# A change to a kernel

A Trainium2 kernel in Tile for eight cores. Each change is traced through the code before it is run; then its result is given, and at the end why.

## The inputs

From the reference program:

~~~python
D_MODEL = 1024
BATCH = 1
SEQ = 1024
DEPTH = 1
GRID_W = 64
CTX_LEN = 256
MIX_W = D_MODEL
F_GROUPS = 4
F_DIM = D_MODEL // 8
FOURIER_W = F_GROUPS * F_DIM
GDN_HEADS = 4
GDN_DK = D_MODEL // 8
GDN_DV = D_MODEL // 8
QK_W = GDN_HEADS * GDN_DK
V_W = GDN_HEADS * GDN_DV
IN_W = FOURIER_W + 2 * QK_W + 2 * V_W + 4 * GDN_HEADS
SHORT_CONV = 3
CHUNK = 64
D_FF = ((8 * D_MODEL // 3 + 127) // 128) * 128
EPS = 1e-6
kernel_name = "hybrid_fourier_gdn_convglu_dit"
_drawn_inputs = setup_float32
def setup_float32(seed: int = 0) -> dict:
    key = jax.random.key(0)
    ks = jax.random.split(key, 20)
    f32 = jnp.float32
    def nrm(k, shape, s):
        return jax.random.normal(k, shape, f32) * s
    L = DEPTH
    x = nrm(ks[0], (BATCH, SEQ, D_MODEL), 1.0)
    c = nrm(ks[1], (BATCH, D_MODEL), 1.0)
    ctx = nrm(ks[2], (BATCH, CTX_LEN, D_MODEL), 1.0)
    c_ctx = nrm(ks[3], (D_MODEL,), 1.0)
    w_ada = nrm(ks[4], (L, D_MODEL, 6 * D_MODEL), 0.5 * D_MODEL ** -0.5)
    b_ada = nrm(ks[5], (L, 6 * D_MODEL), 0.02)
    g_pre_mix = 1.0 + nrm(ks[6], (L, D_MODEL), 0.1)
    g_post_mix = 1.0 + nrm(ks[7], (L, D_MODEL), 0.1)
    g_pre_ffn = 1.0 + nrm(ks[8], (L, D_MODEL), 0.1)
    g_post_ffn = 1.0 + nrm(ks[9], (L, D_MODEL), 0.1)
    w_in = nrm(ks[10], (L, D_MODEL, IN_W), D_MODEL ** -0.5)
    w_qkv_conv = nrm(ks[11], (L, SHORT_CONV, 2 * QK_W + V_W), SHORT_CONV ** -0.5)
    a_log = jnp.log(jax.random.uniform(ks[12], (L, 2, GDN_HEADS), f32, minval=1.0, maxval=16.0))
    dt = jnp.exp(jax.random.uniform(ks[13], (L, 2, GDN_HEADS), f32,
                                    minval=math.log(1e-3), maxval=math.log(1e-1)))
    dt_bias = dt + jnp.log(-jnp.expm1(-dt))
    g_gdn = 1.0 + nrm(ks[14], (L, GDN_DV), 0.1)
    w_fourier = nrm(ks[15], (L, F_GROUPS, F_DIM, F_DIM), F_DIM ** -0.5)
    w_out = nrm(ks[16], (L, MIX_W, D_MODEL), MIX_W ** -0.5)
    w_up = nrm(ks[17], (L, D_MODEL, 2 * D_FF), D_MODEL ** -0.5)
    w_dwc = nrm(ks[18], (L, 3, 3, D_FF), 1.0 / 3.0)
    w_down = nrm(ks[19], (L, D_FF, D_MODEL), D_FF ** -0.5)
    return {"x": x, "c": c, "ctx": ctx, "c_ctx": c_ctx, "w_ada": w_ada, "b_ada": b_ada,
            "g_pre_mix": g_pre_mix, "g_post_mix": g_post_mix, "g_pre_ffn": g_pre_ffn,
            "g_post_ffn": g_post_ffn, "w_in": w_in, "w_qkv_conv": w_qkv_conv, "a_log": a_log,
            "dt_bias": dt_bias, "g_gdn": g_gdn, "w_fourier": w_fourier, "w_out": w_out,
            "w_up": w_up, "w_dwc": w_dwc, "w_down": w_down}
def setup_float32(seed=0):
    import zlib
    import numpy as np
    out = dict(_drawn_inputs(seed))
    spreads = {}
    factors = {'ctx': 19.384, 'c_ctx': 21.404, 'g_gdn': 2.798}
    for name, (base, spread) in spreads.items():
        noise = np.random.default_rng([zlib.crc32(name.encode()), seed]).standard_normal(out[name].shape)
        drawn = base * np.exp(spread * noise) if base else spread * noise
        out[name] = __import__('jax').numpy.asarray(drawn.astype(out[name].dtype))
    for name, factor in factors.items():
        out[name] = (out[name] * factor).astype(out[name].dtype)
    return out
def setup_inputs():
    return {k: jnp.asarray(v).astype(jnp.bfloat16) for k, v in setup_float32(0).items()}
~~~

## The kernel

This version passes the check below. Parts that the changes do not touch are left out, as marked.

~~~python
import numpy as np
import ml_dtypes
from concourse import mybir
import concourse.bass as bass
BF = mybir.dt.bfloat16
F32 = mybir.dt.float32
ACT = mybir.ActivationFunctionType
ALU = mybir.AluOpType
G = [list(range(8))]
NC = 10
CT = (128, 128, 96)
LEVELS = (2, 4, 8, 16, 32, 64)
# ... lines 13 to 22 left out
    ident = np.eye(128)
    anti = ident[::-1]
    perm = np.zeros((8, 128, 257))
# ... lines 26 to 28 left out
        perm[r, r, 256] = 1
# ... lines 30 to 37 left out
    maskadd = np.concatenate([np.where(q >= j, 0, big), np.where(q > j, 0, big)], axis=1)
# ... lines 39 to 43 left out
    cbf = np.concatenate([anti, cc, maskadd, m1] + lv, axis=1)
    sel = np.zeros((32, 10, 128), np.float32)
    for c in range(10):
        sel[[c, 10 + c, 20 + c], c] = 1
    triu = (j <= q).astype(np.float32)
    cf = np.concatenate([triu, np.ones((128, 128))], axis=1).astype(np.float32)
    return _bf(perm), _bf(cs.reshape(8, 128, 8 * 256)), _bf(cbf), np.ascontiguousarray(cf), _bf(sel.reshape(32, 1280))
def kernel(tc, ins, outs):
    nc = tc.nc
    pid = nc.partition_id()
    hh = pid // 2
    dd = pid % 2
    out = outs[0]
    x, ctx, w_in = ins["x"], ins["ctx"], ins["w_in"]
    perm_np, cs_np, cbf_np, cf_np, sel_np = _constants()
    perm_d = nc.inline_tensor(perm_np, name="perm_c")
    cs_d = nc.inline_tensor(cs_np, name="cs_c")
    cbf_d = nc.inline_tensor(cbf_np, name="cbf_c")
    cf_d = nc.inline_tensor(cf_np, name="cf_c")
    sel_d = nc.inline_tensor(sel_np, name="sel_c")
    mm = nc.tensor.matmul
    V, S, P = nc.vector, nc.scalar, nc.gpsimd
    ld = nc.sync.dma_start
    def T(pool, shape, dt=BF, name=None, tag="", bufs=None, offset=None):
        kw = {} if offset is None else {"offset": offset}
        return pool.tile(shape, dt, name=name, tag=tag or name, bufs=bufs, **kw)
    with tc.sbuf_pool(name="cp", bufs=1) as cp, tc.sbuf_pool(name="xp", bufs=1) as xp, \
            tc.sbuf_pool(name="hp", bufs=1) as hp, tc.sbuf_pool(name="wp", bufs=1) as wp, \
            tc.psum_pool(name="pp", bufs=8) as pp:
        def ps(name="ps"):
            return pp.tile([128, 512], F32, name=name, tag="ps")
        mod1 = T(cp, [128, 4], F32, "mod1")
        mod1_all = T(cp, [128, 8, 4], F32, "mod1_all")
# ... lines 77 to 81 left out
        u_all = T(cp, [128, 8, 512], BF, "u_all")
        osend = T(cp, [128, 8, 128], BF, "osend")
# ... lines 84 to 89 left out
        perm, ident = permt[:, 0:128], permt[:, 128:256]
        cbf = T(cp, [128, cbf_np.shape[1]], BF, "cbf")
        cf = T(cp, [128, 256], F32, "cf")
        sel = T(cp, [32, 10, 128], BF, "sel")
        anti = cbf[:, 0:128]
        ccos, csin = cbf[:, 128:256], cbf[:, 256:384]
        maskadd = cbf[:, 384:640]
        m1 = cbf[:, 640:768]
        lvm = [cbf[:, 768 + 64 * k:832 + 64 * k] for k in range(6)]
        triu, onesf = cf[:, 0:128], cf[:, 128:256]
        onesb = T(cp, [128, 128], BF, "onesb")
        sm = T(cp, [128, 16], F32, "sm")
# ... lines 102 to 104 left out
        mhalf, eps = sm[:, 0:1], sm[:, 1:2]
        with tc.collective(replica_groups=G, shared_outs=[t[:] for t in [mod1_all, modc_all, mod2_all, u_all, orecv] + h2_all], sems=12) as cc:
            sems = list(cc.sems)
            def allgather(dst, src):
                sem = sems.pop()
                n = cc.remote_dma_broadcast_einops(dst, src, remote_sem=sem, repeat="R p f -> S p R f")
                cc.wait_inc(sem, n, acquire=[dst])
            def alltoall(dst, src):
                sem = sems.pop()
                n = cc.remote_dma_broadcast_einops(dst, src, remote_sem=sem, rearrange="R p S f -> S p R f")
                cc.wait_inc(sem, n, acquire=[dst])
            c2r = T(cp, [128, 2, 8], BF, "c2r")
# ... lines 117 to 119 left out
            wada1 = T(cp, [128, 8, 256], BF, "wada1")
            ld(out=wada1[:], in_=ins["w_ada"][0][:, bass.ds(pid * 256, 256)].rearrange("(p k) n -> p k n", p=128))
            ld(out=permt[:], in_=perm_d[bass.ds(pid, 1)].rearrange("o p f -> (o p) f"))
            brow = T(cp, [24, 2, 128], BF, "brow")
            S.dma_start(out=brow[0:16, 0, :], in_=ins["b_ada"][0][0:2048].rearrange("(t p) -> t p", p=128))
            S.dma_start(out=brow[16:24, 0, :], in_=ins["g_pre_mix"][0].rearrange("(t p) -> t p", p=128))
            xt = [T(xp, [128, 1024], BF, f"xt{c}", offset=2048 * c) for c in range(NC)]
            def ldx(c):
                src, n, i = (ctx, 2, c) if c < 2 else (x, 8, c - 2)
                ld(out=xt[c][:], in_=src[0][bass.ds((dd * (n - 1 - 2 * i) + i) * 128, 128), :])
            wqkv = T(wp, [128, 8, 3, 128], BF, "wqkv", offset=0)
            for c in range(4):
                ldx(c)
            wab = T(cp, [128, 8, 2], BF, "wab")
            for t in range(2):
                P.dma_start(out=wab[:, :, t:t + 1], in_=w_in[0][:, bass.ds(dd * 4 + hh + (2560 + 8 * t), 1)].rearrange("(k p) n -> p k n", p=128))
            cw = T(cp, [128, 3, 3], BF, "cw")
            for j in range(3):
                P.dma_start(out=cw[:, :, j:j + 1], in_=ins["w_qkv_conv"][0][bass.ds(dd * (2 - 2 * j) + j, 1)].rearrange("o (t g p) -> p t (o g)", p=128, g=4)[:, :, bass.ds(hh, 1)])
            al = T(cp, [1, 2], BF, "al")
            P.dma_start(out=al[:, 0:1], in_=ins["a_log"][0])
# ... lines 141 to 191 stand in the diff
            ss = T(cp, [128, 16], F32, "ss")
            rs = T(cp, [128, 16], F32, "rs")
            junk = T(cp, [128, 1024], BF, "junk")
# ... lines 195 to 200 stand in the diff
            def sumsq(src, col, act):
                if act:
# ... lines 203 to 387 stand in the diff
            UW = T(cp, [128, NC, 2, 128], BF, "UW", tag="sq")
            Xl = [T(hp, [128, NC, 128], BF, f"X{i}", offset=2560 * i) for i in range(6)]
            MT = T(hp, [128, NC, 128], BF, "MT", offset=15360)
            RT = T(hp, [128, NC, 128], BF, "RT", offset=17920)
            TT = T(cp, [128, NC, 128], BF, "TT", tag="hTo")
            Tm = T(cp, [128, NC, 128], BF, "Tm")
# ... lines 394 to 417 stand in the diff
                if c < NC - 1:
                    pst = ps("pst")
                    mm(pst[:, 0:128], GA[:, c, 0, :], UW[:, c, 0, :], start=True, stop=c == 0)
                    if c:
                        mm(pst[:, 0:128], MT[:, c, :], Sp[:], start=False, stop=True)
                    Sn = T(cp, [128, 128], BF, "Sn", bufs=3)
                    V.tensor_copy(Sn[:], pst[:, 0:128])
                    state[0] = Sn
                if c >= 2:
                    po = ps("po")
# ... lines 428 to 434 stand in the diff
                    return t[:, b0:b0 + nb, :].rearrange("p c (b o s) -> p c b o s", o=2, s=s)[:, :, :, h, :]
                def col1(t, c, s, h):
                    return t[:, b0 + c, :].rearrange("p (b o s) -> p b o s", o=2, s=s)[:, :, h, :]
# ... lines 438 to 469 left out
                for c in range(b0, b0 + nb):
                    puw = ps("puw")
                    mm(puw[:, 0:256], TT[:, c, :], F[:, c, :, :], start=True, stop=True)
                    S.copy(UW[:, c, :, :], puw[:, 0:256].rearrange("p (a b) -> p a b", a=2))
                    yield
# ... lines 475 to 481 stand in the diff
                        scan(done[0])
                        done[0] += 1
                    yield
            yTf = T(cp, [128, 4, 128], BF, "yTf")
            yTd = T(cp, [128, 4, 128], BF, "yTd")
            bc = T(cp, [128, 2, 1024], BF, "bc")
            A2 = T(cp, [128, 8], F32, "A2")
# ... lines 489 to 506 stand in the diff
                m2 = T(cp, [2, 256], F32, "m2")
                V.tensor_tensor(m2[:], pm2[0:2, 0:256], b2[:], op=ALU.add)
                pgt = ps("pgt")
                mm(pgt[0:2, 0:256], permt[0:8, 256:257].broadcast_to([8, 2]), g8[:], start=True, stop=True)
# ... lines 511 to 533 stand in the diff
                V.scalar_tensor_tensor(A2[:], A2[:], 1.0, bcol[:, 1, 16:24], op0=ALU.add, op1=ALU.mult)
                yield
                for r in range(4):
                    pbc = ps("pbc")
                    mm(pbc[:], onesb[0:1, :], mod2_all[0:1, 2 * r:2 * r + 2, :], start=True, stop=True)
# ... lines 539 to 559 left out
            for n in range(2):
                for k in range(4):
                    mm(pys[n][:], yTf[:, k, :], wout[k][:, n * 512:(n + 1) * 512], start=k == 0, stop=False)
            po2 = ps("po2")
            ov = orecv[:].rearrange("p (h d) e -> p h d e", d=2)
            mm(po2[:], ident, ov[:, :, 0, :], start=True, stop=False)
            mm(po2[:], anti, ov[:, :, 1, :], start=False, stop=True)
            oss = T(cp, [128, 8], F32, "oss")
            osb = T(cp, [128, 512], BF, "osb", tag="u_my")
            for h in range(4):
                sl = slice(h * 128, (h + 1) * 128)
                if h % 2 == 0:
                    S.activation(junk[:, sl], po2[:, sl], ACT.Square, accum_out=oss[:, h:h + 1])
                else:
                    V.tensor_tensor(osb[:, sl], po2[:, sl], zs[:, sl], op=ALU.mult)
            for h in (1, 3, 0, 2):
                sl = slice(h * 128, (h + 1) * 128)
                if h % 2 == 1:
                    S.activation(junk[:, sl], po2[:, sl], ACT.Square, accum_out=oss[:, h:h + 1])
                else:
                    V.tensor_tensor(osb[:, sl], po2[:, sl], zs[:, sl], op=ALU.mult)
# ... lines 581 to 587 stand in the diff
                    S.activation(Po[:], ident, ACT.Copy, scale=oss[:, 4 + h:5 + h])
                mm(pot[:, h * 128:(h + 1) * 128], osb[:, h * 128:(h + 1) * 128], Po[:], start=True, stop=True)
            S.copy(yTd[:, 0:2, :], pot[:, 0:256].rearrange("p (h t) -> p h t", h=2))
            V.tensor_copy(yTd[:, 2:4, :], pot[:, 256:512].rearrange("p (h t) -> p h t", h=2))
            x2 = T(cp, [128, 1024], F32, "x2", tag="kq")
# ... lines 593 to 616 left out
            for hf in range(2):
                pt = ps("pt")
# ... lines 619 to 687 left out
~~~

## The check

Each version is built for the chip and then run in the instruction-level simulator with its race detector on. The run must end, and the outputs must be finite and agree with the reference within bounds. A version can fail by a data race, a semaphore race, a deadlock, NaN or inf, wrong values, a read of memory that it has not written, or a refusal by the build. The simulator fills memory that was never written with NaN and refuses most reads of bytes that still belong to an earlier tile. Tile gives a tile its slot at its first write; tiles of one tag take their slots in the order in which the code first writes them, while other ready work may be reordered; a deadlock over slots is found when the kernel is built. The race detector takes semaphore waits and drains, with what follows from them, as order. Queue order serves between TensorE's matmuls and transposes, except in the row-tile case below; on another engine it does not order a compute instruction's write after an earlier compute instruction's read, whatever the distance. It also counts as data races, when nothing orders them, two engines on one PSUM bank and 32-partition quadrant, reads included; two matmuls from different row tiles of one tiling mode into one bank and quadrant; and two Pool instructions in which different Q7 cores both read or both write the same 16 partitions, the cores being counted from each operand's start partition. A wait on an engine's compute instruction covers its earlier compute instructions. Most reads of SBUF or PSUM bytes last written under another tensor's name are refused, padding included.

## Change 1, to the kernel above

~~~diff
--- before.py
+++ after.py
@@ -141,51 +141,36 @@
             P.dma_start(out=al[:, 1:2], in_=ins["dt_bias"][0])
             ce = T(cp, [128, 2, 8], F32, "ce")
             c2 = T(cp, [128, 8, 2], BF, "c2")
-            S.activation(ce[:], c2r[:], ACT.Exp, scale=-1.0)
-            V.tensor_scalar(ce[:], ce[:], 1.0, None, op0=ALU.add)
-            V.reciprocal(ce[:], ce[:])
-            V.tensor_tensor(c2[:].rearrange("p k s -> p s k"), c2r[:], ce[:], op=ALU.mult)
-            pm = ps("pm")
-            for j in range(2):
-                for k in range(8):
-                    mm(pm[:, 2 * j:2 * j + 2], wada1[:, k, j * 128:(j + 1) * 128], c2[:, k, :], start=k == 0, stop=k == 7)
-            V.tensor_copy(mod1[:], pm[:, 0:4])
-            allgather(mod1_all[:], mod1[:])
-            V.tensor_copy(wqkv[0:1, 0, 0, 0:1], mod1[0:1, 0:1])
-            for t in range(3):
-                ld(out=wqkv[:, :, t, :], in_=w_in[0][:, bass.ds(hh * 128 + 512 * (t + 1), 128)].rearrange("(k p) n -> p k n", p=128))
-            for c in range(4, NC):
-                ldx(c)
-            ld(out=cf[:], in_=cf_d[:])
-            ld(out=cbf[:], in_=cbf_d[:])
             xo = T(cp, [128, 1024], BF, "xo")
-            ld(out=xo[:], in_=x[0][bass.ds(pid * 128, 128), :])
             wu = T(wp, [128, 8, 512], BF, "wu", offset=18432)
-            ld(out=wu[:], in_=w_in[0][:, 0:512].rearrange("(k p) n -> p k n", p=128))
             wz = T(wp, [128, 8, 512], BF, "wz", offset=26624)
-            ld(out=wz[:], in_=w_in[0][:, 2048:2560].rearrange("(k p) n -> p k n", p=128))
-            ld(out=sel[:], in_=sel_d[:].rearrange("p (c t) -> p c t", c=10))
-            wadac = T(wp, [128, 8, 256], BF, "wadac", offset=43008)
-            ld(out=wadac[:], in_=ins["w_ada"][0][:, bass.ds(pid * 256 + 3072, 256)].rearrange("(p k) n -> p k n", p=128))
             cst = T(cp, [128, 8, 256], BF, "cst")
-            ld(out=cst[:], in_=cs_d[bass.ds(pid, 1)].rearrange("o p (r n) -> (o p) r n", r=8))
             wf = T(cp, [128, 4, 128], BF, "wf")
-            ld(out=wf[:], in_=ins["w_fourier"][0].rearrange("g m d -> m g d"))
-            ld(out=brow[0:16, 1, :], in_=ins["b_ada"][0][3072:5120].rearrange("(t p) -> t p", p=128))
-            ld(out=brow[16:24, 1, :], in_=ins["g_pre_ffn"][0].rearrange("(t p) -> t p", p=128))
             g8 = T(cp, [8, 256], BF, "g8")
-            ld(out=g8[0:4, :], in_=ins["g_post_mix"][0].rearrange("(t n) -> t n", t=4))
-            ld(out=g8[4:8, :], in_=ins["g_post_ffn"][0].rearrange("(t n) -> t n", t=4))
             b2 = T(cp, [2, 256], BF, "b2")
-            ld(out=b2[:], in_=ins["b_ada"][0:1, bass.ds((pid // 4) * 2048 + pid * 256 + 2048, 256)].broadcast_to([2, 256]))
             gg = T(cp, [128, 128], BF, "gg")
-            ld(out=gg[:], in_=ins["g_gdn"][0:1, :].broadcast_to([128, 128]))
             dwr = T(cp, [9, 352], BF, "dwr")
-            ld(out=dwr[:], in_=ins["w_dwc"][0].rearrange("a b n -> (a b) n"))
+            def more_loads():
+                for t in range(3):
+                    ld(out=wqkv[:, :, t, :], in_=w_in[0][:, bass.ds(hh * 128 + 512 * (t + 1), 128)].rearrange("(k p) n -> p k n", p=128))
+                for c in range(4, NC):
+                    ldx(c)
+                ld(out=cf[:], in_=cf_d[:])
+                ld(out=cbf[:], in_=cbf_d[:])
+                ld(out=xo[:], in_=x[0][bass.ds(pid * 128, 128), :])
+                ld(out=wu[:], in_=w_in[0][:, 0:512].rearrange("(k p) n -> p k n", p=128))
+                ld(out=wz[:], in_=w_in[0][:, 2048:2560].rearrange("(k p) n -> p k n", p=128))
+                ld(out=sel[:], in_=sel_d[:].rearrange("p (c t) -> p c t", c=10))
+                ld(out=cst[:], in_=cs_d[bass.ds(pid, 1)].rearrange("o p (r n) -> (o p) r n", r=8))
+                ld(out=wf[:], in_=ins["w_fourier"][0].rearrange("g m d -> m g d"))
+                ld(out=brow[0:16, 1, :], in_=ins["b_ada"][0][3072:5120].rearrange("(t p) -> t p", p=128))
+                ld(out=brow[16:24, 1, :], in_=ins["g_pre_ffn"][0].rearrange("(t p) -> t p", p=128))
+                ld(out=g8[0:4, :], in_=ins["g_post_mix"][0].rearrange("(t n) -> t n", t=4))
+                ld(out=g8[4:8, :], in_=ins["g_post_ffn"][0].rearrange("(t n) -> t n", t=4))
+                ld(out=b2[:], in_=ins["b_ada"][0:1, bass.ds((pid // 4) * 2048 + pid * 256 + 2048, 256)].broadcast_to([2, 256]))
+                ld(out=gg[:], in_=ins["g_gdn"][0:1, :].broadcast_to([128, 128]))
+                ld(out=dwr[:], in_=ins["w_dwc"][0].rearrange("a b n -> (a b) n"))
             bcol = T(cp, [128, 2, 24], F32, "bcol")
-            pb = ps("pb")
-            mm(pb[:, 0:24], brow[:, 0, :], ident[0:24, 0:24], start=True, stop=True)
-            V.tensor_copy(bcol[:, 0, :], pb[:, 0:24])
             A1 = T(cp, [128, 8, 2], F32, "A1")
             B1 = T(cp, [128, 8, 2], F32, "B1")
             B1b = T(cp, [128, 8, 2], BF, "B1b")
@@ -195,6 +180,17 @@
             junk2 = T(cp, [128, 1024], BF, "junk2")
             hT = T(hp, [128, 8, NC * 128], BF, "hT", offset=0)
             hTo = T(cp, [128, 8, 128], BF, "hTo")
+            ws = [T(wp, [128, 8, 384], BF, f"ws{s}", offset=6144 * (s + 1)) for s in range(2)]
+            wabs = T(cp, [128, 2, 8, 2], BF, "wabs")
+            bias = T(cp, [128, 12], F32, "bias")
+            nega = T(cp, [128, 1], F32, "nega")
+            rawp = T(wp, [128, 3, 1284], BF, "rawp", offset=34816)
+            cdg = T(cp, [128, 9, 128], BF, "cdg", tag="QD")
+            cwf = T(cp, [128, 3, 3], F32, "cwf")
+            kq = T(cp, [128, NC, 2, 128], BF, "kq")
+            vT = T(cp, [128, NC, 128], BF, "vT")
+            ET = T(wp, [128, NC, 256], BF, "ET", offset=43008)
+            chunks = ((0, 256, 1), (256, 512, 259), (768, 512, 771))
             def rstd(dst, src, n, w):
                 V.tensor_scalar(dst, src, 1.0 / n, 1e-6, op0=ALU.mult, op1=ALU.add)
                 P.tensor_tensor(dst, dst, mhalf.broadcast_to([128, w]), op=ALU.pow)
@@ -203,185 +199,262 @@
                     S.activation(junk[:], src, ACT.Square, accum_out=ss[:, col:col + 1])
                 else:
                     V.scalar_tensor_tensor(junk2[:], src, 1.0, src, op0=ALU.mult, op1=ALU.mult, accum_out=ss[:, col:col + 1])
-            def norm_pair(c):
-                sumsq(xt[c][:], c, True)
-                sumsq(xt[c + 1][:], c + 1, False)
+            def rst(c):
                 rstd(rs[:, c:c + 2], ss[:, c:c + 2], 1024, 2)
-                for e in (c, c + 1):
-                    Pd = T(cp, [128, 128], BF, "Pd", bufs=3)
-                    V.tensor_scalar(Pd[:], perm, rs[:, e:e + 1], None, op0=ALU.mult)
-                    for k0 in (0, 4):
-                        pt = ps("pt")
-                        for k in range(4):
-                            mm(pt[:, k * 128:(k + 1) * 128], xt[e][:, (k0 + k) * 128:(k0 + k + 1) * 128], Pd[:], start=True, stop=True)
-                        dst = hT[:, k0:k0 + 4, e * 128:(e + 1) * 128]
-                        srcv = pt[:].rearrange("p (k t) -> p k t", k=4)
-                        (V.tensor_copy if k0 == 0 else S.copy)(dst, srcv)
-            norm_pair(0)
-            m1v = mod1_all[:].rearrange("p r (j s) -> p (r j) s", s=2)
-            for s in range(2):
-                V.tensor_tensor(B1[:, :, s], m1v[:, 0:8, s], bcol[:, 0, 0:8], op=ALU.add)
-                V.tensor_tensor(A1[:, :, s], m1v[:, 8:16, s], bcol[:, 0, 8:16], op=ALU.add)
-                V.scalar_tensor_tensor(A1[:, :, s], A1[:, :, s], 1.0, bcol[:, 0, 16:24], op0=ALU.add, op1=ALU.mult)
-            V.tensor_copy(B1b[:], B1[:])
-            ws = [T(wp, [128, 8, 384], BF, f"ws{s}", offset=6144 * (s + 1)) for s in range(2)]
-            norm_pair(2)
-            def scale_weights(s):
-                for k in range(8):
+            def diag(c):
+                Pd = T(cp, [128, 128], BF, "Pd", bufs=3)
+                V.tensor_scalar(Pd[:], perm, rs[:, c:c + 1], None, op0=ALU.mult)
+                return Pd
+            def turn(c, Pd):
+                for k0 in (0, 4):
+                    pt = ps("pt")
+                    for k in range(4):
+                        mm(pt[:, k * 128:(k + 1) * 128], xt[c][:, (k0 + k) * 128:(k0 + k + 1) * 128], Pd[:], start=True, stop=True)
+                    dst = hT[:, k0:k0 + 4, c * 128:(c + 1) * 128]
+                    srcv = pt[:].rearrange("p (k t) -> p k t", k=4)
+                    (V.tensor_copy if k0 == 0 else S.copy)(dst, srcv)
+            def scale_weights(s, ks):
+                for k in ks:
                     V.tensor_scalar(ws[s][:, k, :], wqkv[:, k, :, :].rearrange("p t n -> p (t n)"), A1[:, k, s:s + 1], None, op0=ALU.mult)
-            scale_weights(1)
-            wabs = T(cp, [128, 2, 8, 2], BF, "wabs")
-            for s in range(2):
-                V.tensor_tensor(wabs[:, s, :, :], wab[:], A1[:, :, s:s + 1].broadcast_to([128, 8, 2]), op=ALU.mult)
-            pbi = ps("pbi")
-            for t in range(3):
-                for k in range(8):
-                    mm(pbi[:, 2 * t:2 * t + 2], wqkv[:, k, t, :], B1b[:, k, :], start=k == 0, stop=k == 7)
-            pbb = ps("pbb")
-            for s in range(2):
-                for k in range(8):
-                    mm(pbb[:, 2 * s:2 + 2 * s], B1b[:, k, s:s + 1].broadcast_to([128, 128]), wab[:, k, :], start=k == 0, stop=k == 7)
-            pal = ps("pal")
-            mm(pal[:, 0:2], onesb[0:1, :], al[:], start=True, stop=True)
-            bias = T(cp, [128, 12], F32, "bias")
-            V.tensor_copy(bias[:, 10:12], pal[:, 0:2])
-            V.tensor_copy(bias[:, 0:6], pbi[:, 0:6])
-            V.tensor_copy(bias[:, 6:10], pbb[:, 0:4])
-            for s in range(2):
-                V.tensor_tensor(bias[:, 7 + 2 * s:8 + 2 * s], bias[:, 7 + 2 * s:8 + 2 * s], bias[:, 11:12], op=ALU.add)
-            nega = T(cp, [128, 1], F32, "nega")
-            S.activation(nega[:], bias[:, 10:11], ACT.Exp)
-            rawp = T(wp, [128, 3, 1284], BF, "rawp", offset=34816)
-            for col in (0, 257, 258, 1283):
-                V.memset(rawp[:, :, col:col + 1], 0.0)
-            cdg = T(cp, [128, 9, 128], BF, "cdg", tag="QD")
-            kq = T(cp, [128, NC, 2, 128], BF, "kq")
-            vT = T(cp, [128, NC, 128], BF, "vT")
-            chunks = ((0, 256, 1), (256, 512, 259), (768, 512, 771))
-            def project(ci):
+            def project(ci, t):
                 t0, n, r0 = chunks[ci]
                 s = 1 if ci == 0 else 0
+                pr = ps("pr")
+                for k in range(8):
+                    mm(pr[:, 0:n], ws[s][:, k, t * 128:(t + 1) * 128], hT[:, k, t0:t0 + n], start=k == 0, stop=k == 7)
+                return pr
+            def keep(ci, t, pr):
+                t0, n, r0 = chunks[ci]
+                s = 1 if ci == 0 else 0
+                if t == 1:
+                    V.tensor_scalar(rawp[:, t, r0:r0 + n], pr[:, 0:n], bias[:, 2 * t + s:2 * t + s + 1], None, op0=ALU.add)
+                else:
+                    S.activation(rawp[:, t, r0:r0 + n], pr[:, 0:n], ACT.Identity, bias=bias[:, 2 * t + s:2 * t + s + 1])
+            ET_ = mybir.EngineType
+            with tc.manual_schedule(engines={ET_.PE, ET_.Activation, ET_.DVE}):
+                for col in (0, 257, 258, 1283):
+                    V.memset(rawp[:, :, col:col + 1], 0.0)
+                S.activation(ce[:], c2r[:], ACT.Exp, scale=-1.0)
+                V.tensor_scalar(ce[:], ce[:], 1.0, None, op0=ALU.add)
+                V.reciprocal(ce[:], ce[:])
+                V.tensor_tensor(c2[:].rearrange("p k s -> p s k"), c2r[:], ce[:], op=ALU.mult)
+                pm = ps("pm")
+                for j in range(2):
+                    for k in range(8):
+                        mm(pm[:, 2 * j:2 * j + 2], wada1[:, k, j * 128:(j + 1) * 128], c2[:, k, :], start=k == 0, stop=k == 7)
+                V.tensor_copy(mod1[:], pm[:, 0:4])
+                V.tensor_copy(wqkv[0:1, 0, 0, 0:1], mod1[0:1, 0:1])
+                allgather(mod1_all[:], mod1[:])
+                more_loads()
+                sumsq(xt[0][:], 0, True)
+                pb = ps("pb")
+                mm(pb[:, 0:24], brow[:, 0, :], ident[0:24, 0:24], start=True, stop=True)
+                V.tensor_copy(bcol[:, 0, :], pb[:, 0:24])
+                sumsq(xt[1][:], 1, False)
+                rst(0)
+                sumsq(xt[2][:], 2, True)
+                sumsq(xt[3][:], 3, False)
+                rst(2)
+                d0, d1 = diag(0), diag(1)
+                turn(0, d0)
+                turn(1, d1)
+                m1v = mod1_all[:].rearrange("p r (j s) -> p (r j) s", s=2)
+                bv = lambda a: bcol[:, 0, a:a + 8].unsqueeze(2).broadcast_to([128, 8, 2])
+                V.tensor_tensor(B1[:], m1v[:, 0:8, :], bv(0), op=ALU.add)
+                V.tensor_tensor(A1[:], m1v[:, 8:16, :], bv(8), op=ALU.add)
+                V.scalar_tensor_tensor(A1[:], A1[:], 1.0, bv(16), op0=ALU.add, op1=ALU.mult)
+                V.tensor_copy(B1b[:], B1[:])
+                d2, d3 = diag(2), diag(3)
+                turn(2, d2)
+                turn(3, d3)
+                for s in range(2):
+                    V.tensor_tensor(wabs[:, s, :, :], wab[:], A1[:, :, s:s + 1].broadcast_to([128, 8, 2]), op=ALU.mult)
+                scale_weights(1, range(8))
+                pbi = ps("pbi")
                 for t in range(3):
-                    pr = ps("pr")
                     for k in range(8):
-                        mm(pr[:, 0:n], ws[s][:, k, t * 128:(t + 1) * 128], hT[:, k, t0:t0 + n], start=k == 0, stop=k == 7)
-                    if t == 1:
-                        V.tensor_scalar(rawp[:, t, r0:r0 + n], pr[:, 0:n], bias[:, 2 * t + s:2 * t + s + 1], None, op0=ALU.add)
-                    else:
-                        S.activation(rawp[:, t, r0:r0 + n], pr[:, 0:n], ACT.Identity, bias=bias[:, 2 * t + s:2 * t + s + 1])
+                        mm(pbi[:, 2 * t:2 * t + 2], wqkv[:, k, t, :], B1b[:, k, :], start=k == 0, stop=k == 7)
+                pbb = ps("pbb")
+                for s in range(2):
+                    for k in range(8):
+                        mm(pbb[:, 2 * s:2 + 2 * s], B1b[:, k, s:s + 1].broadcast_to([128, 128]), wab[:, k, :], start=k == 0, stop=k == 7)
+                pal = ps("pal")
+                mm(pal[:, 0:2], onesb[0:1, :], al[:], start=True, stop=True)
+                V.tensor_copy(bias[:, 10:12], pal[:, 0:2])
+                V.tensor_copy(bias[:, 0:6], pbi[:, 0:6])
+                V.tensor_copy(bias[:, 6:10], pbb[:, 0:4])
+                V.tensor_tensor(bias[:, 6:10].rearrange("p (s t) -> p s t", t=2)[:, :, 1], bias[:, 6:10].rearrange("p (s t) -> p s t", t=2)[:, :, 1], bias[:, 11:12].broadcast_to([128, 2]), op=ALU.add)
+                sumsq(xt[4][:], 4, True)
+                S.activation(nega[:], bias[:, 10:11], ACT.Exp)
+                sumsq(xt[5][:], 5, True)
+                p00 = project(0, 1)
+                scale_weights(0, range(4))
+                rst(4)
+                scale_weights(0, range(4, 8))
+                p01 = project(0, 0)
+                keep(0, 1, p00)
+                d4, d5 = diag(4), diag(5)
+                sumsq(xt[7][:], 7, False)
+                sumsq(xt[6][:], 6, True)
+                keep(0, 0, p01)
+                rst(6)
+                turn(4, d4)
+                p02 = project(0, 2)
+                turn(5, d5)
+                keep(0, 2, p02)
+                sumsq(xt[8][:], 8, True)
+                sumsq(xt[9][:], 9, False)
+                rst(8)
+                d6, d7 = diag(6), diag(7)
+                p10 = project(1, 1)
+                turn(6, d6)
+                turn(7, d7)
+                keep(1, 1, p10)
+                p11 = project(1, 0)
+                d8, d9 = diag(8), diag(9)
+                turn(8, d8)
+                turn(9, d9)
+                keep(1, 0, p11)
+                p12 = project(1, 2)
+                pab = ps("pab")
+                for c in range(NC):
+                    for k in range(8):
+                        mm(pab[:, 2 * c:2 * c + 2], hT[:, k, c * 128:(c + 1) * 128], wabs[:, int(c < 2), k, :], start=k == 0, stop=k == 7)
+                keep(1, 2, p12)
+                y = T(cp, [128, 2, NC], F32, "y")
+                abv = pab[:, 0:20].rearrange("p (c w) -> p w c", w=2)
+                V.tensor_tensor(y[:, :, 0:2], abv[:, :, 0:2], bias[:, 8:10].unsqueeze(2).broadcast_to([128, 2, 2]), op=ALU.add)
+                V.tensor_tensor(y[:, :, 2:NC], abv[:, :, 2:NC], bias[:, 6:8].unsqueeze(2).broadcast_to([128, 2, 8]), op=ALU.add)
+                ya = T(cp, [128, 2, NC], F32, "ya")
+                S.activation(ya[:, 1, :], y[:, 1, :], ACT.Abs)
+                S.activation(ya[:, 0, :], y[:, 0, :], ACT.Exp, scale=-1.0)
+                S.activation(ya[:, 1, :], ya[:, 1, :], ACT.Exp, scale=-1.0)
+                S.activation(ya[:, 1, :], ya[:, 1, :], ACT.Ln, bias=1.0)
+                beta = T(cp, [128, NC], F32, "beta")
+                V.tensor_scalar(beta[:], ya[:, 0, :], 1.0, None, op0=ALU.add)
+                V.reciprocal(beta[:], beta[:])
+                V.tensor_copy(cwf[:], cw[:])
+                for t in range(3):
+                    for j in range(3):
+                        V.tensor_scalar(cdg[:, 3 * t + j, :], ident, cwf[:, t, j:j + 1], None, op0=ALU.mult)
+                p20 = project(2, 1)
+                V.scalar_tensor_tensor(ya[:, 1, :], y[:, 1, :], 0.0, ya[:, 1, :], op0=ALU.max, op1=ALU.add)
+                gv = T(cp, [128, NC], F32, "gv")
+                V.tensor_scalar(gv[:], ya[:, 1, :], nega[:], -1.0, op0=ALU.mult, op1=ALU.mult)
+                S.activation(sm[:, 4:5], ya[:, 1, 0:1], ACT.Exp)
+                keep(2, 1, p20)
+                p21 = project(2, 0)
+                pgc = ps("pgc")
+                mm(pgc[:, 0:NC], triu, gv[:], start=True, stop=True)
+                mm(pgc[:, 16:16 + NC], onesf, gv[:], start=True, stop=True)
+                gc = T(cp, [128, 2, 16], F32, "gc")
+                V.tensor_copy(gc[:, :, 0:NC], pgc[:, 0:32].rearrange("p (a b) -> p a b", a=2)[:, :, 0:NC])
+                gcc, gl = gc[:, 0, 0:NC], gc[:, 1, 0:NC]
+                Rs = T(cp, [128, 3, NC], BF, "Rs")
+                R1 = T(cp, [128, NC], F32, "R1")
+                V.tensor_copy(Rs[:, 0, :], gcc)
+                V.tensor_tensor(R1[:], gcc, Rs[:, 0, :], op=ALU.subtract)
+                V.tensor_copy(Rs[:, 1, :], R1[:])
+                V.tensor_tensor(R1[:], R1[:], Rs[:, 1, :], op=ALU.subtract)
+                V.tensor_copy(Rs[:, 2, :], R1[:])
+                p22 = project(2, 2)
+                keep(2, 0, p21)
+                prw = ps("prw")
+                prb = prw[:].bitcast(BF)
+                nc.tensor.transpose(prb[0:30, 0:128], Rs[:].rearrange("p s c -> p (s c)"), ident)
+                Rr = T(cp, [30, 128], BF, "Rr")
+                V.tensor_copy(Rr[:], prb[0:30, 0:128])
+                cj = T(cp, [128, NC], F32, "cj")
+                V.tensor_scalar(cj[:], gcc, -1.0, None, op0=ALU.mult)
+                ex = T(cp, [128, 3, NC], F32, "ex")
+                V.tensor_copy(ex[:, 0, :], gcc)
+                V.tensor_tensor(ex[:, 1, :], gl, gcc, op=ALU.subtract)
+                V.tensor_copy(ex[:, 2, :], gl)
+                keep(2, 2, p22)
+                S.activation(ex[:], ex[:], ACT.Exp)
+                V.tensor_scalar(ex[:, 0, :], ex[:, 0, :], -1.0, None, op0=ALU.mult)
+            eqT = T(xp, [128, NC, 128], BF, "eqT", offset=16384)
+            def decays(c):
+                pe = ps("pe")
+                mm(pe[:, 0:384], sel[0:30, c, :], Rr[:].unsqueeze(1).broadcast_to([30, 3, 128]), start=True, stop=False)
+                mm(pe[:, 0:256], ident, maskadd, start=False, stop=True)
+                S.activation(ET[:, c, :], pe[:, 0:256], ACT.Exp, bias=cj[:, c:c + 1])
+                S.activation(eqT[:, c, :], pe[:, 256:384], ACT.Exp)
+            sse = T(cp, [128, NC, 2], F32, "sse")
+            prt = T(cp, [128, NC, 2], F32, "prt")
+            cb = T(cp, [128, NC], F32, "cb")
+            kd = T(cp, [128, NC], F32, "kd")
+            V.memset(sm[:, 6:7], -0.5)
+            V.memset(sm[:, 7:8], 0.5)
+            expo = sm[:, 6:8]
+            sq = T(cp, [128, NC, 2, 128], BF, "sq")
+            def silu2(dst, src, tag, view=lambda a: a):
+                th = T(cp, [128, 512], F32, "th", tag=tag)
+                n = src.shape[-1]
+                S.activation(th[:, 0:n], src, ACT.Tanh, scale=0.5)
+                V.scalar_tensor_tensor(dst, view(th[:, 0:n]), 1.0, view(src), op0=ALU.add, op1=ALU.mult)
             def conv(ci):
                 t0, n, r0 = chunks[ci]
+                c0, c1 = t0 // 128, (t0 + n) // 128
                 for t in (1, 0, 2):
                     pc = ps("pc")
                     for j in range(3):
                         mm(pc[:, 0:n], cdg[:, 3 * t + j, :], rawp[:, t, r0 - 1 + j:r0 - 1 + j + n], start=j == 0, stop=j == 2)
-                    c0, c1 = t0 // 128, (t0 + n) // 128
                     dst = vT[:, c0:c1, :] if t == 2 else kq[:, c0:c1, t, :]
-                    S.activation(dst, pc[:, 0:n].rearrange("p (c t) -> p c t", t=128), ACT.Silu)
-            project(0)
-            scale_weights(0)
-            norm_pair(4)
-            project(1)
-            cwf = T(cp, [128, 3, 3], F32, "cwf")
-            V.tensor_copy(cwf[:], cw[:])
-            for t in range(3):
-                for j in range(3):
-                    V.tensor_scalar(cdg[:, 3 * t + j, :], ident, cwf[:, t, j:j + 1], None, op0=ALU.mult)
-            norm_pair(6)
-            norm_pair(8)
-            pab = ps("pab")
-            for c in range(NC):
-                for k in range(8):
-                    mm(pab[:, 2 * c:2 * c + 2], hT[:, k, c * 128:(c + 1) * 128], wabs[:, int(c < 2), k, :], start=k == 0, stop=k == 7)
-            project(2)
+                    silu2(dst, pc[:, 0:n], ("junk", "junk2")[(t + ci) % 2], lambda a: a.rearrange("p (c t) -> p c t", t=128))
+                V.tensor_tensor(sq[:, c0:c1], kq[:, c0:c1], kq[:, c0:c1], op=ALU.mult)
+            def norms(ci):
+                t0, n, r0 = chunks[ci]
+                c0, c1 = t0 // 128, (t0 + n) // 128
+                pg = ps("pg")
+                for c in range(c0, c1):
+                    for w in range(2):
+                        mm(pg[:, 2 * (c - c0) + w:2 * (c - c0) + w + 1], sq[:, c, w, :], onesb[:, 0:1], start=True, stop=True)
+                pgv = pg[:, 0:2 * (c1 - c0)].rearrange("p (c w) -> p c w", w=2)
+                V.tensor_scalar(sse[:, c0:c1, 1], pgv[:, :, 1], 0.25, 1e-6, op0=ALU.mult, op1=ALU.add)
+                V.tensor_scalar(sse[:, c0:c1, 0], pgv[:, :, 0], 128.0, 512e-6, op0=ALU.mult, op1=ALU.add)
+                V.reciprocal(cb[:, c0:c1], sse[:, c0:c1, 1])
+                V.scalar_tensor_tensor(cb[:, c0:c1], cb[:, c0:c1], 0.25, beta[:, c0:c1], op0=ALU.mult, op1=ALU.mult)
+                V.tensor_tensor(kd[:, c0:c1], ex[:, 1, c0:c1], cb[:, c0:c1], op=ALU.mult)
+                P.tensor_tensor(prt[:, c0:c1, :], sse[:, c0:c1, :], expo.unsqueeze(1).broadcast_to([128, c1 - c0, 2]), op=ALU.pow)
+            conv(0)
+            for c in range(4):
+                decays(c)
+            conv(1)
+            norms(0)
+            conv(2)
+            norms(1)
+            for c in range(4, NC):
+                decays(c)
+            norms(2)
             sumsq(xo[:], 10, False)
             rstd(rs[:, 10:11], ss[:, 10:11], 1024, 1)
             Pdo = T(cp, [128, 128], BF, "Pd", bufs=3)
             V.tensor_scalar(Pdo[:], ident, rs[:, 10:11], None, op0=ALU.mult)
-            y = T(cp, [128, 2, NC], F32, "y")
-            abv = pab[:, 0:20].rearrange("p (c w) -> p w c", w=2)
-            V.tensor_tensor(y[:, :, 0:2], abv[:, :, 0:2], bias[:, 8:10].unsqueeze(2).broadcast_to([128, 2, 2]), op=ALU.add)
-            V.tensor_tensor(y[:, :, 2:NC], abv[:, :, 2:NC], bias[:, 6:8].unsqueeze(2).broadcast_to([128, 2, 8]), op=ALU.add)
-            ya = T(cp, [128, 2, NC], F32, "ya")
-            S.activation(ya[:], y[:], ACT.Abs)
-            S.activation(ya[:], ya[:], ACT.Exp, scale=-1.0)
-            S.activation(ya[:], ya[:], ACT.Ln, bias=1.0)
-            lnb = T(cp, [128, NC], F32, "lnb")
-            V.scalar_tensor_tensor(lnb[:], y[:, 0, :], 0.0, ya[:, 0, :], op0=ALU.min, op1=ALU.subtract)
-            V.scalar_tensor_tensor(ya[:, 1, :], y[:, 1, :], 0.0, ya[:, 1, :], op0=ALU.max, op1=ALU.add)
-            gv = T(cp, [128, NC], F32, "gv")
-            V.tensor_scalar(gv[:], ya[:, 1, :], nega[:], -1.0, op0=ALU.mult, op1=ALU.mult)
-            ex = T(cp, [128, 4, NC], F32, "ex")
-            pgc = ps("pgc")
-            mm(pgc[:, 0:NC], triu, gv[:], start=True, stop=True)
-            mm(pgc[:, 16:16 + NC], onesf, gv[:], start=True, stop=True)
-            gc = T(cp, [128, 2, 16], F32, "gc")
-            V.tensor_copy(gc[:, :, 0:NC], pgc[:, 0:32].rearrange("p (a b) -> p a b", a=2)[:, :, 0:NC])
-            gcc, gl = gc[:, 0, 0:NC], gc[:, 1, 0:NC]
-            R0 = T(cp, [128, 2, NC], F32, "R0")
-            V.tensor_scalar(R0[:, 0, :], gcc, float(-0.5 * np.log(128.0)), None, op0=ALU.add)
-            V.tensor_tensor(R0[:, 1, :], gcc, lnb[:], op=ALU.add)
             for k0 in (0, 4):
                 pt = ps("pt")
                 for k in range(4):
                     mm(pt[:, k * 128:(k + 1) * 128], xo[:, (k0 + k) * 128:(k0 + k + 1) * 128], Pdo[:], start=True, stop=True)
                 for k in range(4):
                     V.tensor_scalar(hTo[:, k0 + k, :], pt[:, k * 128:(k + 1) * 128], A1[:, k0 + k, 0:1], B1[:, k0 + k, 0:1], op0=ALU.mult, op1=ALU.add)
-            conv(0)
-            conv(1)
-            conv(2)
-            sq = T(cp, [128, NC, 2, 128], BF, "sq")
-            pg = ps("pg")
-            for c0, c1 in ((0, 6), (6, 10)):
-                V.tensor_tensor(sq[:, c0:c1], kq[:, c0:c1], kq[:, c0:c1], op=ALU.mult)
-                for c in range(c0, c1):
-                    for w in range(2):
-                        mm(pg[:, 2 * c + w:2 * c + w + 1], sq[:, c, w, :], onesb[:, 0:1], start=True, stop=True)
-            zs = T(cp, [128, 512], BF, "zs")
-            pz = ps("pz")
-            for k in range(8):
-                mm(pz[:], hTo[:, k, :], wz[:, k, :], start=k == 0, stop=k == 7)
-            S.activation(zs[:], pz[:], ACT.Silu)
             pu = ps("pu")
             for k in range(8):
                 mm(pu[:], hTo[:, k, :], wu[:, k, :], start=k == 0, stop=k == 7)
             V.tensor_copy(u_my[:], pu[:])
             allgather(u_all[:], u_my[:])
+            zs = T(cp, [128, 512], BF, "zs")
+            pz = ps("pz")
+            for k in range(8):
+                mm(pz[:], hTo[:, k, :], wz[:, k, :], start=k == 0, stop=k == 7)
+            silu2(zs[:], pz[:], "junk")
+            wadac = T(cp, [128, 8, 256], BF, "wadac", tag="wada1")
+            ld(out=wadac[:], in_=ins["w_ada"][0][:, bass.ds(pid * 256 + 3072, 256)].rearrange("(p k) n -> p k n", p=128))
             wout = [T(xp, [128, 1024], BF, f"wout{k}", offset=2048 * k) for k in range(8)]
             for k in range(8):
                 ld(out=wout[k][:], in_=ins["w_out"][0][k * 128:(k + 1) * 128, :])
             wup = T(cp, [128, 2, 8, 352], BF, "wup")
             for t in (1, 0):
                 ld(out=wup[:, t], in_=ins["w_up"][0][:, bass.ds(pid * 352 + 2816 * t, 352)].rearrange("(k p) n -> p k n", p=128))
-            wadar = T(cp, [128, 8, 256], BF, "wadar", tag="wada1")
-            ld(out=wadar[:], in_=ins["w_ada"][0][:, bass.ds((pid // 4) * 2048 + pid * 256 + 2048, 256)].rearrange("(p k) n -> p k n", p=128))
-            lnr = T(cp, [128, NC, 2], F32, "lnr")
-            S.activation(lnr[:], pg[:, 0:20].rearrange("p (c w) -> p c w", w=2), ACT.Ln, bias=eps)
-            R = T(cp, [128, 2, NC], F32, "R")
-            V.scalar_tensor_tensor(R[:], lnr[:].rearrange("p c w -> p w c"), -0.5, R0[:], op0=ALU.mult, op1=ALU.add)
-            Rs = T(cp, [128, 2, 3, NC], BF, "Rs")
-            R1 = T(cp, [128, 2, NC], F32, "R1")
-            V.tensor_copy(Rs[:, :, 0, :], R[:])
-            V.tensor_tensor(R1[:], R[:], Rs[:, :, 0, :], op=ALU.subtract)
-            V.tensor_copy(Rs[:, :, 1, :], R1[:])
-            V.tensor_tensor(R1[:], R1[:], Rs[:, :, 1, :], op=ALU.subtract)
-            V.tensor_copy(Rs[:, :, 2, :], R1[:])
-            prw = ps("prw")
-            prb = prw[:].bitcast(BF)
-            for w in range(2):
-                nc.tensor.transpose(prb[0:30, w * 128:(w + 1) * 128], Rs[:, w, :, :].rearrange("p s c -> p (s c)"), ident)
-            Rr = T(cp, [30, 3, 128], BF, "Rr")
-            V.tensor_copy(Rr[:, 0:2, :], prb[0:30, 0:256].rearrange("p (w t) -> p w t", w=2))
-            V.tensor_copy(Rr[:, 2, :], prb[0:30, 0:128])
-            cj = T(cp, [128, NC], F32, "cj")
-            V.scalar_tensor_tensor(cj[:], lnr[:, :, 1], -0.5, gcc, op0=ALU.mult, op1=ALU.subtract)
-            V.tensor_tensor(R1[:, 0, :], cj[:], gl, op=ALU.add)
-            V.tensor_copy(ex[:, 0, :], lnb[:])
-            V.tensor_copy(ex[:, 1, :], R[:, 1, :])
-            V.tensor_copy(ex[:, 2, :], R1[:, 0, :])
-            V.tensor_copy(ex[:, 3, :], gl)
-            S.activation(ex[:], ex[:], ACT.Exp)
-            V.tensor_scalar(ex[:, 1, :], ex[:, 1, :], -1.0, None, op0=ALU.mult)
             GA = T(cp, [128, NC, 3, 128], BF, "GA")
             F = T(cp, [128, NC, 2, 128], BF, "F")
             QD = T(cp, [128, NC, 128], BF, "QD")
@@ -394,24 +467,17 @@
             for i in range(6):
                 P.memset(Xl[i][:], 0.0)
             def prep(c):
-                pe = ps("pe")
-                mm(pe[:, 0:384], sel[0:30, c, :], Rr[:].rearrange("p w t -> p (w t)"), start=True, stop=False)
-                mm(pe[:, 0:256], ident, maskadd, start=False, stop=True)
-                E = T(cp, [128, 256], BF, "E", bufs=3)
-                eq = T(cp, [128, 128], BF, "eq", bufs=3)
-                S.activation(E[:], pe[:, 0:256], ACT.Exp, bias=cj[:, c:c + 1])
                 pk = ps("pk")
                 mm(pk[:, 0:256], kq[:, c, 1, :], kq[:, c, :, :], start=True, stop=True)
-                V.tensor_tensor(GA[:, c, 1:3, :], pk[:, 0:256].rearrange("p (a b) -> p a b", a=2), E[:].rearrange("p (a b) -> p a b", a=2), op=ALU.mult)
-                S.activation(eq[:], pe[:, 256:384], ACT.Exp)
-                P.tensor_tensor(QD[:, c, :], kq[:, c, 0, :], eq[:], op=ALU.mult)
+                V.scalar_tensor_tensor(GA[:, c, 1:3, :], pk[:, 0:256].rearrange("p (a b) -> p a b", a=2), cb[:, c:c + 1], ET[:, c, :].rearrange("p (a b) -> p a b", a=2), op0=ALU.mult, op1=ALU.mult)
+                P.tensor_tensor(QD[:, c, :], kq[:, c, 0, :], eqT[:, c, :], op=ALU.mult)
                 pkt = ps("pkt")
                 pkb = pkt[:].bitcast(BF)
                 nc.tensor.transpose(pkb[:, 0:128], kq[:, c, 1, :], ident)
                 nc.tensor.transpose(pkb[:, 128:256], vT[:, c, :], ident)
-                S.activation(F[:, c, 0, :], pkb[:, 128:256], ACT.Copy, scale=ex[:, 0, c:c + 1])
-                V.tensor_scalar(F[:, c, 1, :], pkb[:, 0:128], ex[:, 1, c:c + 1], None, op0=ALU.mult)
-                S.activation(GA[:, c, 0, :], pkb[:, 0:128], ACT.Copy, scale=ex[:, 2, c:c + 1])
+                S.activation(F[:, c, 0, :], pkb[:, 128:256], ACT.Copy, scale=prt[:, c, 1:2])
+                V.tensor_scalar(F[:, c, 1, :], pkb[:, 0:128], ex[:, 0, c:c + 1], None, op0=ALU.mult)
+                S.activation(GA[:, c, 0, :], pkb[:, 0:128], ACT.Copy, scale=kd[:, c:c + 1])
             state, ready, done = [None], set(), [0]
             def scan(c):
                 Sp = state[0]
@@ -428,7 +494,7 @@
                     mm(po[:, 0:128], GA[:, c, 1, :], UW[:, c, 0, :], start=True, stop=False)
                     mm(po[:, 0:128], RT[:, c, :], Sp[:], start=False, stop=True)
                     i = c - 2
-                    S.copy(osend[:, bass.ds(dd * (7 - 2 * i) + i, 1), :], po[:, 0:128].unsqueeze(1))
+                    S.activation(osend[:, bass.ds(dd * (7 - 2 * i) + i, 1), :], po[:, 0:128].unsqueeze(1), ACT.Copy, scale=prt[:, c, 0:1])
             def batch(b0, nb):
                 flat = lambda t: t[:, b0:b0 + nb, :].rearrange("p c t -> p (c t)")
                 def cols(t, s, h):
@@ -475,7 +541,7 @@
                     pw = ps("pw")
                     mm(pw[:, 0:256], UW[:, c, 1, :], GA[:, c, 0:2, :], start=True, stop=False)
                     mm(pw[:, 128:256], ident, QD[:, c, :], start=False, stop=True)
-                    V.scalar_tensor_tensor(MT[:, c, :], ident, ex[:, 3, c:c + 1], pw[:, 0:128], op0=ALU.mult, op1=ALU.add)
+                    V.scalar_tensor_tensor(MT[:, c, :], ident, ex[:, 2, c:c + 1], pw[:, 0:128], op0=ALU.mult, op1=ALU.add)
                     S.copy(RT[:, c, :], pw[:, 128:256])
                     ready.add(c)
                     while done[0] in ready:
@@ -489,18 +555,37 @@
             B2 = T(cp, [128, 8], F32, "B2")
             AB = T(cp, [128, 2, 512], BF, "AB", tag="junk2")
             def filler():
-                V.tensor_tensor(zs[:].rearrange("p (h e) -> p h e", h=4), zs[:].rearrange("p (h e) -> p h e", h=4), gg[:].unsqueeze(1).broadcast_to([128, 4, 128]), op=ALU.mult)
+                V.scalar_tensor_tensor(zs[:].rearrange("p (h e) -> p h e", h=4), zs[:].rearrange("p (h e) -> p h e", h=4), 0.5, gg[:].unsqueeze(1).broadcast_to([128, 4, 128]), op0=ALU.mult, op1=ALU.mult)
                 pmc = ps("pmc")
                 for j in range(2):
                     for k in range(8):
                         mm(pmc[:, j:j + 1], wadac[:, k, j * 128:(j + 1) * 128], c2[:, k, 0:1], start=k == 0, stop=k == 7)
                 V.tensor_copy(modc[:], pmc[:, 0:2])
                 allgather(modc_all[:], modc[:])
+                wadar = T(cp, [128, 8, 256], BF, "wadar", tag="wada1")
+                ld(out=wadar[:], in_=ins["w_ada"][0][:, bass.ds((pid // 4) * 2048 + pid * 256 + 2048, 256)].rearrange("(p k) n -> p k n", p=128))
                 yield
                 pb2 = ps("pb2")
                 mm(pb2[:, 0:24], brow[:, 1, :], ident[0:24, 0:24], start=True, stop=True)
                 V.tensor_copy(bcol[:, 1, :], pb2[:, 0:24])
                 yield
+                for t, tab in ((0, ccos), (1, csin)):
+                    pf = ps("pf")
+                    mm(pf[:], tab, wf[:].rearrange("m g d -> m (g d)"), start=True, stop=True)
+                    S.copy(AB[:, t, :], pf[:])
+                    yield
+                for gi in range(4):
+                    pl = ps("pl")
+                    for r in range(8):
+                        mm(pl[:, 0:256], u_all[:, r, gi * 128:(gi + 1) * 128], cst[:, r, :], start=r == 0, stop=r == 7)
+                    cl = T(cp, [128, 256], BF, "cl", bufs=2)
+                    V.tensor_copy(cl[:], pl[:, 0:256])
+                    yield
+                    py = ps("py")
+                    mm(py[:, 0:128], AB[:, 0, gi * 128:(gi + 1) * 128], cl[:, 0:128], start=True, stop=False)
+                    mm(py[:, 0:128], AB[:, 1, gi * 128:(gi + 1) * 128], cl[:, 128:256], start=False, stop=True)
+                    V.tensor_copy(yTf[:, gi, :], py[:, 0:128])
+                    yield
                 pm2 = ps("pm2")
                 for k in range(8):
                     mm(pm2[0:2, 0:256], c2[:, k, 0:1].broadcast_to([128, 2]), wadar[:, k, :], start=k == 0, stop=k == 7)
@@ -511,23 +596,6 @@
                 V.tensor_tensor(mod2[:], m2[:], pgt[0:2, 0:256], op=ALU.mult)
                 allgather(mod2_all[:], mod2[:])
                 yield
-                for t, tab in ((0, ccos), (1, csin)):
-                    pf = ps("pf")
-                    mm(pf[:], tab, wf[:].rearrange("m g d -> m (g d)"), start=True, stop=True)
-                    S.copy(AB[:, t, :], pf[:])
-                    yield
-                for gi in range(4):
-                    pl = ps("pl")
-                    for r in range(8):
-                        mm(pl[:, 0:256], u_all[:, r, gi * 128:(gi + 1) * 128], cst[:, r, :], start=r == 0, stop=r == 7)
-                    cl = T(cp, [128, 256], BF, "cl", bufs=2)
-                    V.tensor_copy(cl[:], pl[:, 0:256])
-                    yield
-                    py = ps("py")
-                    mm(py[:, 0:128], AB[:, 0, gi * 128:(gi + 1) * 128], cl[:, 0:128], start=True, stop=False)
-                    mm(py[:, 0:128], AB[:, 1, gi * 128:(gi + 1) * 128], cl[:, 128:256], start=False, stop=True)
-                    V.tensor_copy(yTf[:, gi, :], py[:, 0:128])
-                    yield
                 mcv = modc_all[:].rearrange("p r j -> p (r j)")
                 V.tensor_tensor(B2[:], mcv[:, 0:8], bcol[:, 1, 0:8], op=ALU.add)
                 V.tensor_tensor(A2[:], mcv[:, 8:16], bcol[:, 1, 8:16], op=ALU.add)
@@ -581,7 +649,7 @@
             rstd(oss[:, 4:8], oss[:, 0:4], 128, 4)
             pot = ps("pot")
             for h in range(4):
-                Po = T(cp, [128, 128], BF, f"Po{h}", tag="E" if h < 2 else "eq", bufs=3)
+                Po = T(cp, [128, 128], BF, f"Po{h}", tag="Pd", bufs=3)
                 if h % 2 == 0:
                     V.tensor_scalar(Po[:], ident, oss[:, 4 + h:5 + h], None, op0=ALU.mult)
                 else:
~~~

### Trace

1. Hunks in order.
- 141–191: the silu of `c2r`, the `mod1` matmuls and the first allgather move down; the loads go into `more_loads()`; `wadac` leaves pool `wp`.
- 195–200: `ws`, `wabs`, `bias`, `nega`, `rawp`, `cdg`, `cwf`, `kq`, `vT` are declared early; `ET` is new in `wp` at 43008.
- 203–387: `norm_pair` splits into `rst`, `diag`, `turn`; `project` splits into `project`, `keep`; a `manual_schedule` covers PE, Activation and DVE. New are `decays`, `silu2`, `norms`, `eqT`, and `th` under tags `junk` and `junk2`. `wadac` takes tag `wada1`.
- 394–434: `prep` and `scan` use `cb`, `ET`, `eqT`, `prt`, `kd`.
- 475: column 3 of `ex` becomes 2.
- 489–533: `zs` is scaled by 0.5, `wadar` loads in the filler, the Fourier part moves up.
- 581: `Po` moves from tags `E`/`eq` to `Pd`.

2. Early loads. The copy into `wqkv[0:1, 0, 0, 0:1]` precedes the `wqkv` loads, and the t=0 load overwrites that byte range. It reads `mod1`, written just before. `xt[0..3]`, `brow` half 0, `wab` and `al` load above the block; `xt[4..9]`, `cf`, `cbf` load in `more_loads()`, before their readers in code order. `pb` reads `permt` and `brow[:, 0, :]`, both loaded. Nothing is read before a writer here.

3. Can the fixed order on three engines lock over `Pd` (bufs=3)? d0, d1, d2 take slots 0, 1, 2; d3 takes slot 0 after `turn(0)`, which stands earlier on PE. d4 and d5 take slots 1 and 2, after `turn(1)` and `turn(2)`. d6 and d7 take 0 and 1, after `turn(3)` and `turn(4)`. d8 and d9 take 2 and 0, after `turn(5)` and `turn(6)`. Each release is written earlier than its claimant, so `Pd` holds.

4. PSUM, 8 slots of one bank. In the manual block a projection such as p10 is open beside two `pt`; each has an evacuation (`keep` or copy) within the next few tiles. Around `p12`, `pab`, `p20` and `p21`, `pgc` at most about five are open. In `pgc` the two groups complete singly and use columns 0–9 and 16–25; the second start clears bits but not data, as the Trainium skill's PSUM page states, so the first result survives. In `decays`, the start matmul covers 0–383 and the second adds to 0–255. That closes.

5. Projection inputs. Chunk 0 uses `hT` columns 0–255 (turns 0, 1) and `ws[1]`, scaled in full before `pbi`. Chunk 1 uses columns 256–767 (turns 2–5) and `ws[0]`, scaled in two halves before p10. Chunk 2 uses 768–1279 (turns 6–9), all before p20. `rawp` column ranges are 1–256, 259–770, 771–1282, with zeroed 0, 257, 258, 1283. All bytes have writers.

6. Numerics. `silu2` gives (tanh(x/2)+1)·x = 2·silu(x). So k' = 2k, q' = 2q, v' = 2v. For k: 0.25·k'² + 1e-6 is k²+eps; `cb` = 0.25·beta/(k²+eps), and k'k' carries 4, so the product is right. `prt` column 1 is (k²+eps)^0.5 or its inverse, by `expo` = sm[6:8] = (-0.5, 0.5): column 0 is power -0.5, column 1 power +0.5. For q: 128·q'² + 512e-6 = 512(q²+eps), whose root inverse is 1/(2·sqrt(128)) times the norm, matching q' = 2q. `F[.,0]` holds v'·|k|, with the factor 2 absorbed by `kd`·k', where k' = 2k and `cb` carries 0.25: 2·2·0.25 = 1. The scale is consistent.

7. Offsets. `rawp` is 3·1284·2 = 7704 bytes, 34816–42520; `ET` is 10·256·2 = 5120 bytes, 43008–48128. `eqT` takes 2560 bytes at 16384 in `xp`, over `xt[8]` and `xt[9]`, last read in `turn(8)` and `turn(9)` before any `decays`. `wout` ends at 16384. Nothing collides.

8. Tags `junk` and `junk2`, one slot each (pool `bufs=1`). `junk` and `junk2` are first written by `sumsq(xt[0][:], 0, True)` and `sumsq(xt[1][:], 1, False)`, so they hold the slots first. `conv(0)` with t=1 has `("junk", "junk2")[(1+0) % 2]`, so `th` wants the `junk2` slot; t=0 wants `junk`. Question: when is each older tile released? A release depends on all accessors of the tile.

9. For `junk2` the last printed access is `sumsq(xo[:], 10, False)`, written after the convolutions. It needs the `xo` load and the earlier writes of `junk2`, and stands outside the manual block, so other ready work may be reordered and it can run before the first `th`. On a strictly written order it would lock too; on reordering it is only a hazard. `AB`, also on `junk2`, comes later in the line.

10. For `junk` the printed tail still has `S.activation(junk[:, sl], po2[:, sl], ACT.Square, accum_out=oss[:, h:h + 1])` for h = 0, 2 and then 1, 3. These are accessors of the same Python object; no printed line rebinds it. So `junk` stays in its slot until these squares finish. The first `th` with tag `junk` (conv(0), t=0) cannot be written until then.

11. Follow the tail back. `po2` is a product of `orecv`, the receive side for `osend`; `osend` is written by `scan`, which needs `GA`, `QD` and `RT`; those need `kq` and `vT`, written by `silu2` from `th`. The t=0 conv writes `kq[:, 0:2, 0, :]` from that very `th`. So `th` waits for the release of `junk`, the release waits for the squares on `po2`, and `po2` waits for `th`. No reordering opens the cycle. In the old text tag `junk` showed no second tile, and Silu wrote `kq` directly; the change brings in the second tenant. `zs` with tag `junk` joins the same queue.

12. Remaining places. `wada1` then `wadac` then `wadar`: the readers of each precede the next tile (`pm`, then `pmc`, then `pm2`). `Po` on `Pd` with three slots and four tiles: the fourth waits for the first matmul into `pot`, which has its operands. `ex` has three rows, and column 2 is exp(gl), as used.

13. Weighing: the cycle over the single `junk` slot is certain on every schedule and found when the kernel is built, ahead of any run. The left-out lines could only alter it by rebinding `junk` before the tail, which nothing printed suggests. Forecast: the build ends in a slot deadlock.

Verdict before the run: it deadlocks (chance of passing: 7 in 100).

### Result

The version deadlocked.

~~~text
concourse.bass_interp.DeadlockException: Deadlock detected!
Tile wadar_1100 (needed by I-1101, InstDMACopy from kernel.py::566) is waiting for a slot of tag 'wada1' of pool 'cp' (bufs=1); all of that tag's slots are held by wadac_932.
Tile th_738 (needed by I-739, InstActivation from kernel.py::394) is waiting for a slot of tag 'junk' of pool 'cp' (bufs=1); all of that tag's slots are held by junk_194.
Tile QD_955 (needed by I-1002, InstTensorTensor from kernel.py::473) is waiting for a slot of tag 'QD' (without tag= or offset=, a tile's tag is its name) of pool 'cp' (bufs=1); all of that tag's slots are held by cdg_204.
Tile gp0_1823 (needed by I-1835, InstMemset from kernel.py::711) is waiting for a slot of tag 'gp0' (without tag= or offset=, a tile's tag is its name) of pool 'hp' (bufs=1); live tiles on the bytes of that tag's free slots: X0_957.
Tile gp1_1824 (needed by I-1848, InstMemset from kernel.py::711) is waiting for a slot of tag 'gp1' (without tag= or offset=, a tile's tag is its name) of pool 'hp' (bufs=1); live tiles on the bytes of that tag's free slots: X1_958.
Tile gp2_1825 (needed by I-1861, InstMemset from kernel.py::711) is waiting for a slot of tag 'gp2' (without tag= or offset=, a tile's tag is its name) of pool 'hp' (bufs=1); live tiles on the bytes of that tag's free slots: X2_959.
Tile wdn3_1707 (needed by I-1718, InstDMACopy from kernel.py::624) is waiting for a slot of tag 'wdn3' (without tag= or offset=, a tile's tag is its name) of pool 'wp' (bufs=1); live tiles on the bytes of that tag's free slots: wu_180.
Tile wdn4_1708 (needed by I-1720, InstDMACopy from kernel.py::624) is waiting for a slot of tag 'wdn4' (without tag= or offset=, a tile's tag is its name) of pool 'wp' (bufs=1); live tiles on the bytes of that tag's free slots: wu_180, wz_181.
[cut]
~~~

## Trying a fix

Steps 10 and 11 found this: `th_738` waits for the one slot of tag `junk` in pool `cp`, held by `junk_194` until the tail's squares. The repair tried here gives `th` bytes without later accessors; `xt[0]` and `xt[1]`, dead after their turns, cost no space.

~~~diff
--- before.py
+++ after.py
@@ -389,6 +389,7 @@
             expo = sm[:, 6:8]
             sq = T(cp, [128, NC, 2, 128], BF, "sq")
-            def silu2(dst, src, tag, view=lambda a: a):
-                th = T(cp, [128, 512], F32, "th", tag=tag)
+            ths = [T(xp, [128, 512], F32, f"th{i}", offset=2048 * i) for i in range(2)]
+            def silu2(dst, src, slot, view=lambda a: a):
+                th = ths[slot]
                 n = src.shape[-1]
                 S.activation(th[:, 0:n], src, ACT.Tanh, scale=0.5)
@@ -402,5 +403,5 @@
                         mm(pc[:, 0:n], cdg[:, 3 * t + j, :], rawp[:, t, r0 - 1 + j:r0 - 1 + j + n], start=j == 0, stop=j == 2)
                     dst = vT[:, c0:c1, :] if t == 2 else kq[:, c0:c1, t, :]
-                    silu2(dst, pc[:, 0:n], ("junk", "junk2")[(t + ci) % 2], lambda a: a.rearrange("p (c t) -> p c t", t=128))
+                    silu2(dst, pc[:, 0:n], (t + ci) % 2, lambda a: a.rearrange("p (c t) -> p c t", t=128))
                 V.tensor_tensor(sq[:, c0:c1], kq[:, c0:c1], kq[:, c0:c1], op=ALU.mult)
             def norms(ci):
@@ -447,5 +448,5 @@
             for k in range(8):
                 mm(pz[:], hTo[:, k, :], wz[:, k, :], start=k == 0, stop=k == 7)
-            silu2(zs[:], pz[:], "junk")
+            silu2(zs[:], pz[:], 0)
             wadac = T(cp, [128, 8, 256], BF, "wadac", tag="wada1")
             ld(out=wadac[:], in_=ins["w_ada"][0][:, bass.ds(pid * 256 + 3072, 256)].rearrange("(p k) n -> p k n", p=128))
~~~

Each scratch tile is 2048 bytes, at 0 and 2048 of `xp`. It waits only for `turn(0)` or `turn(1)`, and `wout[0]` and `wout[1]` follow its last silu in program order, so no cycle returns. `junk` keeps one tenant and `junk2` adds `AB`, as before. The pool does not grow. The other listed waits look like followers, but the message is cut, and a hidden slot, race or accuracy fault remains possible. Chance of passing: 77 in 100.

The patched version passed the check.

The pass confirms that moving `th` off `junk` opens the cycle; the patched version was not run on a chip. The patch cures the fault and keeps the two alternating scratch tiles. "bytes without later accessors" is false: `wout[0]` and `wout[1]` load there later. These loads now also wait for the last `th` uses. Moving `th` off `junk` alone was not run, so the need to move it off `junk2` as well is unproven.

## Why change 1 failed

Tile's release of a tile depends on all its accessors, wherever they stand, so an early and a late use of one object hold a single slot through everything between. The rule comes from the language's release step, and the message bears it out. In the kernel before the change `ACT.Silu` wrote `kq` and `vT` directly, and no other printed tile used tag `junk`, so nothing that the late squares need waited for that slot.

On a chip. The build stops while the instructions are being ordered, so no program exists and nothing reaches a chip.

The trace in hindsight. The forecast was right, and steps 10 and 11 decided it. Step 11 lists `QD` among the needs of `scan`; the printed lines reach it only through `RT`, which leaves the cycle as it is. Step 11's aside, "`zs` with tag `junk`", is false: `zs` has its own tag, and the `th` made by `silu2(zs[:], pz[:], "junk")` takes tag `junk`. Step 6's "1/(2·sqrt(128)) times the norm" is wrong as written: the inverse root of 512(q²+eps) is 1/(2·sqrt(128)) divided by the norm, which leaves its conclusion as it is. Step 4's "at most about five" is an estimate. The patched version removes step 9's hazard on `junk2` by taking `th` off both tags. Step 13 assumed that no left-out line rebinds `junk` before the tail; the holder that the message names agrees with that.

To carry over. When a change puts a new tile on the tag of a single-slot scratch tile, find the old tile's last access anywhere in the kernel, and check whether that access depends on what the new tile produces.
